# A change to a kernel

A Trainium2 kernel in raw Bass for eight cores. Each change is traced through the code before it is run; then its result is given, and at the end why.

## The inputs

From the reference program:

~~~python
D_MODEL = 1024
BATCH = 8
SEQ = 2048
DEPTH = 2
GRID_W = 64
CTX_LEN = 256
N_MIXERS = 2
N_HEADS = 16
HEAD_DIM = D_MODEL // N_HEADS
NA_KH = 8
NA_KW = 16
NA_QCB = NA_KW
NA_KCB = 2 * NA_KW
WA_KV_HEADS = 4
WA_GROUPS = N_HEADS // WA_KV_HEADS
WA_WINDOW = 128
WA_BLOCK = 128
D_FF = 2816
FFN_RES = 0.5
ROPE_BASE = 10000.0
N_MOD = 9
ALPHA = (2 * DEPTH) ** 0.25
BETA = (8 * DEPTH) ** -0.25
LN_EPS = 1e-5
NEG_INF = -1e30
N_NA_LAYERS = (DEPTH + 1) // 2
N_WA_LAYERS = DEPTH // 2
def setup_inputs(seed: int = 0) -> dict:
    key = jax.random.key(seed)
    ks = jax.random.split(key, 16)
    f32 = jnp.float32
    dq = N_HEADS * HEAD_DIM
    dkv = WA_KV_HEADS * HEAD_DIM
    def nrm(k, shape, s):
        return jax.random.normal(k, shape, f32) * s
    return {
        "x": nrm(ks[0], (BATCH, SEQ, D_MODEL), 1.0),
        "c": nrm(ks[1], (BATCH, D_MODEL), 1.0),
        "ctx": nrm(ks[2], (BATCH, CTX_LEN, D_MODEL), 1.0),
        "c_ctx": nrm(ks[3], (D_MODEL,), 1.0),
        "w_mod": nrm(ks[4], (DEPTH, D_MODEL, N_MOD * D_MODEL), 0.5 * D_MODEL ** -0.5),
        "b_mod": nrm(ks[5], (DEPTH, N_MOD * D_MODEL), 0.02),
        "ln_g": 1.0 + nrm(ks[6], (DEPTH, 3, D_MODEL), 0.02),
        "ln_b": nrm(ks[7], (DEPTH, 3, D_MODEL), 0.02),
        "ffn_w_in": nrm(ks[8], (DEPTH, 2, D_MODEL, 2 * D_FF), D_MODEL ** -0.5),
        "ffn_w_out": nrm(ks[9], (DEPTH, 2, D_FF, D_MODEL), BETA * D_FF ** -0.5),
        "na_w_qkv": nrm(ks[10], (N_NA_LAYERS, D_MODEL, 3 * dq), D_MODEL ** -0.5),
        "na_w_o": nrm(ks[11], (N_NA_LAYERS, dq, D_MODEL), BETA * dq ** -0.5),
        "na_rpb": nrm(ks[12], (N_NA_LAYERS, N_HEADS, 2 * NA_KH - 1, 2 * NA_KW - 1), 0.1),
        "wa_w_qkv": nrm(ks[13], (N_WA_LAYERS, D_MODEL, dq + 2 * dkv), D_MODEL ** -0.5),
        "wa_w_o": nrm(ks[14], (N_WA_LAYERS, dq, D_MODEL), BETA * dq ** -0.5),
        "wa_sinks": nrm(ks[15], (N_WA_LAYERS, N_HEADS), 0.5),
    }
~~~

## The kernel

This version passes the check below. Parts that the changes do not touch are left out, as marked.

~~~python
import itertools
import numpy as np
from contextlib import ExitStack
import concourse.bass as bass
import concourse.mybir as mybir
from concourse.bass_utils import run_bass_kernel_spmd
F32 = mybir.dt.float32
BF16 = mybir.dt.bfloat16
AF = mybir.ActivationFunctionType
ALU = mybir.AluOpType
D = 1024
KC = 8
S = 2048
CT = 256
T = S + CT
FF = 2816
NH = 16
GW = 64
ROWS = 32
DEPTH = 2
ALPHA = (2 * DEPTH) ** 0.25
LN_EPS = 1e-5
NEG = -1e30
SLOT = 2048
NSLOT = 9
LOOKAHEAD = 3
FC = 22
PART = 11
MODW = 256
NMOD = 9 * D // MODW
LPS = NMOD // 3
TILES = [(0, 512), (512, 512), (1024, 512), (1536, 512), (2048, 256)]
def rs_na(r):
    return min(max(r - 4, 0), ROWS - 8)
def tiles_of(l):
    if l == 0:
        return [(64 * r, 64 * rs_na(r), 512) for r in range(ROWS)] + [(S + 64 * i, 0, 0) for i in range(4)]
    out = []
    for i in range(16):
        lo, hi = max(i - 1, 0), min(i + 1, 15)
        out += [(128 * i, 128 * lo, 128 * (hi - lo + 1))] * 2
    return out
def key_blocks(k0, n):
    blocks = [[(n, 128, 16, 0)], [(n + 128, 128, 17, 0)]]
    ends = []
    k = k0
    while k < k0 + n:
        p = k % 128
        w_ = min(128 - p, k0 + n - k)
        (blocks.append if w_ == 128 else ends.extend)([(k - k0, w_, k // 128, p)])
        k += w_
    return blocks + [ends] if ends else blocks
def schedule():
    steps = []
# ... lines 55 to 60 left out
    def get(key):
        loads.append(key)
        steps.append(("get", len(loads) - 1))
        return len(loads) - 1
    def mod_step(count=1):
        for _ in range(count):
            if modq:
                l, i = modq.pop(0)
                steps.append(("mod", l, i, get(("mod", l, i))))
    def mod_ensure(l, ii, n=LPS):
        while modq and modq[0] < (l, LPS * ii + n):
            mod_step()
    def drip():
        if carry:
            steps.extend(carry.pop(0)[1])
    def before(t):
        while any(g[0] == t for g in carry):
            drip()
    def ln_groups(l, i, t, k, nxt):
        gs = [[("lnA", t, k)], [("lnB", t, k)]]
        for c in range(0, KC, 2):
            g = [("apply", l, i, t, k, c)]
            if nxt is not None and t in nxt[2]:
                g.append(("u", nxt[0], nxt[1], t, c))
            gs.append(g)
        if nxt is None:
            gs[-1].append(("store", t))
        return gs
# ... lines 89 to 113 left out
    def ffn(l, w, tiles, nxt):
        i = 0 if w == 0 else 2
        mod_ensure(l, i, 2 * LPS // 3 if (l, w) == (0, 0) else LPS)
        for part in range(2):
            j0 = PART * part
            def av(j, t, wi):
                before(t)
                steps.append(("av", j - j0, t, wi, t == tiles[-1]))
                drip()
# ... lines 123 to 149 left out
            wis = [get(("wout", l, w, j, min(2, j0 + PART - j))) for j in range(j0, j0 + PART, 2)]
            def out(t, c, last):
                bank = n_out[0] % 4 if part else 4 + n_out[0] % 4
                n_out[0] += 1
                steps.append(("out", l, i, c, t, PART, bank, wis, last))
# ... lines 155 to 160 left out
            mod_step()
    def na_fill(pr, bank, tabs):
        wi = get(("qkw", pr))
        for t in range(5):
# ... lines 165 to 170 left out
        wi = tabs[pr] = get(("vtb", pr))
        for t in range(5):
            b = bank()
            for half in range(2):
                steps.append(("pj", 0, "v", pr, t, half, b, wi, False))
                yield
    def wa_kfill(g, bank):
        wi = get(("kw", g))
        for t in range(8):
            b = bank()
            for half in range(2):
                steps.append(("pj", 1, "k", 2 * g, t, half, b, wi, False))
                yield
        steps.append(("pj", 1, "kc", 2 * g, 8, 1, bank(), wi, True))
        yield
    def wa_qfill(pr, bank):
        wi = get(("qw", pr))
        for t in range(8):
            b = bank()
            for half in range(2):
                steps.append(("pj", 1, "q", pr, t, half, b, wi, t == 7 and half == 1))
                yield
    def mod_fill(count):
        for _ in range(count):
            mod_step()
            yield
    def mixer(l, qtiles, nxt):
# ... lines 198 to 200 left out
        def first_bank():
            turn[0] += 1
            return turn[0] % 4
        def aux_bank():
            return 7
        if l == 0:
# ... lines 207 to 223 left out
        X, G = n_tile[0], n_group[0]
        def spread(g):
            pr, ii, q0, k0, n = tl[4 * g]
            steps.append(("bd", l, G + g, pr, q0, X + 4 * g))
        def scores(x):
            if x % 4 == 0 and x + 4 < len(tl):
                spread(x // 4 + 1)
            pr, ii, q0, k0, n = tl[x]
            steps.append(("S", l, X + x, pr, ii, q0, k0, n, tabs.get(pr), l == 0 and ii == per - 1))
        def turned(x):
            og = (x - 6) // 4 if x >= 6 and (x - 6) % 4 == 0 and (x - 6) // 4 < len(tl) // 4 else None
            if og is not None:
                opr, oq = tl[4 * og][0], tl[4 * og][2]
                og = (G + og, opr, oq)
            tile = tl[x] if x < len(tl) else None
            if tile or og:
                steps.append(("T", l, X + x, tile, og))
        def product(x):
            pr, ii, q0, k0, n = tl[x]
            steps.append(("PV", l, X + x, pr, k0, n))
            if x % 4 == 3:
                steps.append(("norm", l, X + x - 3, G + x // 4))
        kgen = [None]
# ... lines 247 to 250 left out
        for x in range(len(tl) + 7):
# ... lines 252 to 254 left out
            if x < len(tl):
                pr, ii = tl[x][:2]
                if ii == 0:
                    gens, pieces = [], 0
                    if pr < 7:
                        if l == 0:
                            gens, pieces = [mod_fill(2), na_fill(pr + 1, aux_bank, tabs)], 32
                        else:
                            if pr % 2 == 0:
                                kgen[0] = wa_kfill(pr // 2 + 1, aux_bank) if pr < 6 else iter(())
                            gens = [mod_fill(1), itertools.islice(kgen[0], 10), wa_qfill(pr + 1, aux_bank)]
                            pieces = 26
                    else:
                        gens, pieces = [mod_fill(4)], 4
                    fill = itertools.chain(*gens)
# ... lines 270 to 279 left out
        wo = [get(("wo", l, j)) for j in range(4)]
        def out(t, c, last):
            bank = n_out[0] % 4
            n_out[0] += 1
            steps.append(("out", l, 1, c, t, 0, bank, wo, last))
# ... lines 285 to 297 left out
    def __init__(self, e):
        self.e = e
        self.got = {}
    def wait_ge(self, s, value):
        if value > self.got.get(id(s), 0):
            self.got[id(s)] = value
            self.e.wait_ge(s, value)
def build_program():
    nc = bass.Bass("TRN2", target_bir_lowering=False, dynamic_dma_scratch_size=4096)
    def din(name, shape):
        return nc.dram_tensor(name, list(shape), F32, kind="ExternalInput").ap()
# ... lines 309 to 317 left out
    na_qk = din("na_w_qk", [8, 128, KC * 256])
    na_vt = din("na_w_v_tb", [8, 128, KC * 128 + 960])
    na_o = din("na_w_o", [D, D])
    wa_q = din("wa_w_q", [8, 128, KC * 256])
    wa_k = din("wa_w_k", [4, 128, KC * 256])
    wa_v = din("wa_w_v", [128, KC * 256])
    wa_o = din("wa_w_o", [D, D])
    wa_sk = din("wa_sk", [128, NH])
    rope_cs = din("rope_cs", [128, 8, 2, 256])
    consts = din("consts", [128, 3, 128])
    outT = nc.dram_tensor("outT", [D, S], F32, kind="ExternalOutput").ap()
    steps, loads = schedule()
    with ExitStack() as es:
        def sb(name, shape, dt):
            return es.enter_context(nc.sbuf_tensor(name, list(shape), dt))
        hT = sb("hT", [128, KC, T], F32)
        uT = sb("uT", [128, KC, T], BF16)
        ring = sb("ring", [128, NSLOT, SLOT], BF16)
        ARENA_N = (PART + 1) * T
        arena = sb("arena", [128, ARENA_N], BF16)
        work = sb("work", [128, 9216], BF16)
# ... lines 339 to 352 left out
        psum = es.enter_context(nc.psum_tensor("psum", [128, 8 * 512], F32))
        banks = [psum[:, 512 * i:512 * (i + 1)] for i in range(8)]
        ident, onesd = cst[:, 0, :], cst[:, 1, :]
        mask = cst[:, 2, :]
        def shaped(flat, shape):
            if len(shape) == 1:
                return flat
            names = " ".join(f"a{i}" for i in range(len(shape)))
            return flat.rearrange(f"p ({names}) -> p {names}", **{f"a{i}": int(n) for i, n in enumerate(shape)})
        def view(buf, off, shape, dt=BF16):
            n = int(np.prod(shape))
            if dt == F32:
                return shaped(buf[:, off:off + 2 * n].bitcast(F32), shape)
            return shaped(buf[:, off:off + n], shape)
        def ring_view(si, off, shape):
            return shaped(ring[:, si, off:off + int(np.prod(shape))], shape)
        gT = view(arena, 0, [PART, T])
        qO = view(arena, 0, [8, T])
        kT = view(arena, 8 * T, [2, T])
# ... lines 372 to 379 left out
        PTb = view(work, 1536, [2, 768])
        Osb = view(work, 3072, [2, 4, 64])
        qbd = view(work, 3584, [2, 4, 128])
        rope = view(work, 5120, [8, 2, 256])
        rot = view(arena, 0, [8, T // 2], F32)[:, 0:4, S // 2:T // 2]
        def turn_bank(x):
            b = banks[4 + x % 2].bitcast(BF16)
            return b[:, 0:768], b[:, 768:1024]
        def sem(name):
            return es.enter_context(nc.semaphore("s_" + name))
        s_init, s_cst, s_rope, s_outd = sem("init"), sem("cst"), sem("rope_in"), sem("outd")
# ... lines 391 to 395 left out
        s_av, s_sa, s_g, s_y, s_z = sem("av"), sem("sa"), sem("g"), sem("y"), sem("z")
        s_zq, s_st, s_mean, s_m2, s_var, s_lnv, s_rstd = (sem(n) for n in ("zq", "st", "mean", "m2", "var", "lnv", "rstd"))
        s_sub, s_mul, s_aff = sem("sub"), sem("mul"), sem("aff")
        s_bd, s_pj, s_pe, s_rm, s_rp, s_sk, s_zq0 = sem("bd"), sem("pj"), sem("pj_act"), sem("rope_mul"), sem("rope"), sem("sink"), sem("bd_zero")
        s_S, s_m, s_ex, s_T, s_ptd, s_pta = (sem(n) for n in ("scores", "max", "exp", "turned", "pt_dve", "pt_act"))
        s_half, s_pv, s_rc, s_nm, s_ota, s_otd = (sem(n) for n in ("half", "pv", "recip", "normed", "ot_act", "ot_dve"))
        def flat(wi, width):
            return ring[:, wi % NSLOT, 0:width]
        def load_dma(wi):
# ... lines 405 to 418 left out
            if key[0] == "vtb":
                return flat(wi, KC * 128 + 960), na_vt[key[1]]
            if key[0] == "qw":
                return flat(wi, KC * 256), wa_q[key[1]]
            if key[0] == "kw":
                return flat(wi, KC * 256), wa_k[key[1]]
            return flat(wi, KC * 256), wa_v
        def landed(wi):
            return 16 * (wi // NSLOT + 1)
        def turned_by_act(l, x):
            return x % 3 == 1 if l == 0 else x % 4 != 3
        def ln_col(l, i):
            return l * 3 + i + 1
        def u_engine(l, i, c):
            return "dve" if (l, i) == (0, 0) and c < 4 else "act" if (l, i) == (0, 0) and c < 6 else "pool"
# ... lines 434 to 437 left out
        def _(e):
# ... lines 439 to 441 left out
            e.dma_start(out=lnb_sb[:], in_=lnb).then_inc(s_init, 16)
            e.dma_start(out=sk_sb[:], in_=wa_sk).then_inc(s_init, 16)
            for t, (off, n) in enumerate(TILES):
                if t == 1:
# ... lines 446 to 460 left out
        INIT = 16 * 5
        @block.gpsimd
        def _(e):
            w = Waiter(e)
            e.dma_start(out=cst[:], in_=consts).then_inc(s_cst, 16)
            def load(wi):
                if wi < len(loads):
                    dst, src = load_dma(wi)
                    e.dma_start(out=dst, in_=src).then_inc(s_slot[wi % NSLOT], 16)
            for wi in range(LOOKAHEAD):
                load(wi)
# ... lines 472 to 474 left out
            for st in steps:
                if st[0] == "get":
                    wi = st[1] + LOOKAHEAD
                    if wi >= NSLOT:
                        w.wait_ge(*used[wi - NSLOT])
                    load(wi)
                elif st[0] == "mod":
# ... lines 482 to 491 left out
                            used[wi] = (s_y, n_y)
                elif st[0] == "pj":
                    n_pj += st[5] == 1
                    if st[5] == 1 and st[1] == 1 and st[2] in ("k", "q"):
                        n_rp += 1
                    elif st[5] == 1:
                        n_pe += 1
                    ready[st[1], st[2], st[3]] = (n_pe, n_rp)
                    if st[8]:
                        used[st[7]] = (s_pj, n_pj)
                elif st[0] == "zero":
                    if n_s:
                        w.wait_ge(s_S, n_s)
                    e.memset(qbd, 0.0).then_inc(s_zq0, 1)
                    n_zero += 1
                elif st[0] == "bd":
                    _, l, g, pr, q0, x0 = st
                    w.wait_ge(s_zq0, n_zero)
                    if n_s:
                        w.wait_ge(s_S, n_s)
                    w.wait_ge(s_pe, ready[l, "q", pr][0])
                    w.wait_ge(s_rp, ready[l, "q", pr][1])
                    for h in range(2):
                        p0 = 64 * h
# ... lines 516 to 518 left out
                        else:
                            m = e.tensor_copy(out=qbd[p0:p0 + 64, g % 2, h::2, :], in_=qv.rearrange("p (a b) -> p a b", a=2))
                    m.then_inc(s_bd, 1)
                elif st[0] == "S":
                    n_s += 1
                    if st[9]:
                        used[st[8]] = (s_S, n_s)
                elif st[0] == "rope":
                    w.wait_ge(s_aff, n_aff)
                    e.dma_start(out=rope, in_=rope_cs).then_inc(s_rope, 16)
                elif st[0] == "apply":
                    n_aff += 2
                elif st[0] == "u" and u_engine(st[1], st[2], st[4]) == "pool":
# ... lines 532 to 546 left out
        def _(e):
            w = Waiter(e)
            w.wait_ge(s_init, INIT)
            e.activation(out=scb[:], in_=ccs[:], func=AF.Silu).then_inc(s_scb, 1)
            z_at = {}
            n_av = n_z = n_stc = n_mul = n_var = 0
# ... lines 553 to 555 left out
            def exps(upto):
                while pend and pend[0][0] <= upto:
                    x, l, n, count = pend.pop(0)
                    extra = l
                    w.wait_ge(s_m, count)
                    if x - 2 in t_at:
                        w.wait_ge(s_T, t_at[x - 2])
                    base = 1024 * (x % 2)
                    e.activation(out=Pb[:, x % 2, 0:n + 256 + extra], in_=psum[:, base + 512 - n:base + 768 + extra], func=AF.Exp,
                                 scale=1.0, bias=nm[:, x % 8:x % 8 + 1], accum_out=sums[:, x % 8:x % 8 + 1]).then_inc(s_ex, 1)
            for st in steps:
# ... lines 567 to 593 left out
                elif st[0] == "sq":
# ... lines 595 to 600 left out
                    e.activation(out=zb[:, b, 0:n], in_=hT[:, c, off:off + n], func=AF.Copy)
                    e.activation(out=zq[:, b, 0:n], in_=hT[:, c, off:off + n], func=AF.Square).then_inc(s_zq, 1)
                    n_stc += 1
                elif st[0] == "lnA":
# ... lines 605 to 607 left out
                    w.wait_ge(s_st, KC * n_var)
                    e.activation(out=mean_sb[:, k, 0:n], in_=banks[4 + 2 * k][:, 0:n], func=AF.Copy).then_inc(s_mean, 1)
                elif st[0] == "lnB":
                    _, t, k = st
                    n = TILES[t][1]
                    w.wait_ge(s_zero, 1)
                    w.wait_ge(s_var, n_var)
                    e.activation(out=tmpA[:, k, 0:n], in_=tmpA[:, k, 0:n], func=AF.Ln, bias=eps_col[:, 0:1]).then_inc(s_lnv, 1)
                    w.wait_ge(s_lnv, n_var)
                    e.activation(out=tmpA[:, k, 0:n], in_=tmpA[:, k, 0:n], func=AF.Exp, scale=-0.5).then_inc(s_rstd, 1)
                elif st[0] == "apply":
                    _, l, i, t, k, c0 = st
# ... lines 620 to 627 left out
                elif st[0] == "pj":
                    _, l, kind, pr, t, half, b, wi, last = st
                    if half == 0:
                        continue
                    n_pj += 1
                    if l == 0 and kind in ("k", "q"):
                        off, n = TILES[t]
                        w.wait_ge(s_pj, n_pj)
                        dst = qO[:, pr, off:off + n] if kind == "q" else kT[:, pr % 2, off:off + n]
                        e.activation(out=dst, in_=banks[b][:, 0:n], func=AF.Copy, scale=0.125 if kind == "q" else 1.0).then_inc(s_pe, 1)
                    elif l == 0:
                        n = 4 if t < 4 else 2
                        w.wait_ge(s_pj, n_pj)
                        e.activation(out=Vn[:, pr % 2, 4 * t:4 * t + n, :].rearrange("p a b -> p (a b)"), in_=banks[b][:, 0:128 * n],
                                     func=AF.Copy).then_inc(s_pe, 1)
                    elif kind == "v":
                        w.wait_ge(s_pj, n_pj)
                        e.activation(out=Vw[:, 2 * t:2 * t + 2, :].rearrange("p a b -> p (a b)"), in_=banks[b][:, :],
                                     func=AF.Copy).then_inc(s_pe, 1)
                    elif kind == "kc":
                        w.wait_ge(s_pj, n_pj)
                        e.activation(out=kT[:, pr // 2 % 2, S:T], in_=banks[b][:, 0:256], func=AF.Copy, scale=0.125).then_inc(s_pe, 1)
                elif st[0] == "S":
                    _, l, x, pr, ii, q0, k0, n, wi, last = st
                    n_s += 1
                    pend.append((x, l, n, n_s))
                elif st[0] == "T":
# ... lines 655 to 657 left out
                    if tile:
                        exps(x)
                        if turned_by_act(l, x):
                            nb = 128 * len(key_blocks(tile[3], tile[4]))
                            w.wait_ge(s_T, n_t)
                            if x - 2 in t_at:
                                w.wait_ge(s_pv, n_pv_at[x - 2])
                            e.activation(out=PTb[:, x % 2, 0:nb], in_=turn_bank(x)[0][:, 0:nb], func=AF.Copy).then_inc(s_pta, 1)
                    if og and turned_by_act(l, x):
                        w.wait_ge(s_T, n_t)
                        e.activation(out=qO[:, og[1], og[2]:og[2] + 256], in_=turn_bank(x)[1], func=AF.Copy).then_inc(s_ota, 1)
                    if tile:
                        exps(x + 2)
        @block.vector
        def _(e):
# ... lines 673 to 675 left out
            for l in range(DEPTH):
                for i in range(3):
                    a = 1.0 if (l == DEPTH - 1 and i == 2) else ALPHA
                    e.tensor_scalar(out=lng_sb[:, l, i, :], in0=lng_sb[:, l, i, :], scalar1=a, scalar2=None,
                                    op0=ALU.mult).then_inc(s_lnsc, 1)
                    e.tensor_scalar(out=lnb_sb[:, l, i, :], in0=lnb_sb[:, l, i, :], scalar1=a, scalar2=None,
                                    op0=ALU.mult).then_inc(s_lnsc, 1)
# ... lines 683 to 687 left out
            for st in steps:
                if st[0] == "mod":
                    _, l, i, wi = st
                    NJ = MODW // 128
# ... lines 692 to 730 left out
                elif st[0] == "out":
# ... lines 732 to 744 left out
                    e.scalar_tensor_tensor(out=hv, in0=banks[bank][:, 0:n], scalar=Gcol[:, l, i, c, s_:s_ + 1],
                                           in1=hv, op0=ALU.mult, op1=ALU.add).then_inc(s_z, 1)
                elif st[0] == "lnA":
                    _, t, k = st
                    n = TILES[t][1]
                    n_m2 += 1
                    w.wait_ge(s_mean, n_m2)
                    e.tensor_tensor(out=tmpA[:, k, 0:n], in0=mean_sb[:, k, 0:n], in1=mean_sb[:, k, 0:n], op=ALU.mult).then_inc(s_m2, 1)
                    w.wait_ge(s_m2, n_m2)
                    w.wait_ge(s_st, KC * n_m2)
                    e.tensor_tensor(out=tmpA[:, k, 0:n], in0=banks[5 + 2 * k][:, 0:n], in1=tmpA[:, k, 0:n],
                                    op=ALU.subtract).then_inc(s_var, 1)
                elif st[0] == "apply":
# ... lines 758 to 763 left out
                    for c in (c0, c0 + 1):
                        hv = hT[:, c, off:off + n]
                        n_mul += 1
                        w.wait_ge(s_sub, n_mul)
                        e.tensor_tensor(out=hv, in0=hv, in1=tmpA[:, k, 0:n], op=ALU.mult).then_inc(s_mul, 1)
                    aff_at[t] = n_mul
                elif st[0] == "pj":
                    _, l, kind, pr, t, half, b, wi, last = st
                    if half == 0:
                        continue
                    n_pj += 1
                    if l == 1 and kind in ("k", "q"):
                        n_rp += 1
                        dst = qO[:, pr, 256 * t:256 * t + 256] if kind == "q" else kT[:, pr // 2 % 2, 256 * t:256 * t + 256]
                        w.wait_ge(s_rope, 16)
                        w.wait_ge(s_pj, n_pj)
                        w.wait_ge(s_rp, n_rp - 1)
                        e.tensor_tensor(out=rot, in0=banks[b].rearrange("p (a b) -> p a b", a=4),
                                        in1=rope[:, t, :, :].rearrange("p a (b c) -> p (a b) c", b=2), op=ALU.mult).then_inc(s_rm, 1)
                        w.wait_ge(s_rm, n_rp)
                        a, b_, k8 = (2, 0, 8.0) if kind == "q" else (0, 2, 0.125)
                        e.scalar_tensor_tensor(out=dst.rearrange("p (a b) -> p a b", a=2), in0=rot[:, a:a + 2, :], scalar=k8,
                                               in1=rot[:, b_:b_ + 2, :], op0=ALU.mult, op1=ALU.add).then_inc(s_rp, 1)
                elif st[0] == "S":
                    _, l, x, pr, ii, q0, k0, n, wi, last = st
                    n_s += 1
                    base = 1024 * (x % 2)
                    w.wait_ge(s_S, n_s)
                    if l == 1 and ii < 2:
                        e.tensor_copy(out=psum[:, base + 768:base + 769], in_=sk_sb[:, 2 * pr + ii:2 * pr + ii + 1]).then_inc(s_sk, 1)
                        n_sk += 1
                        w.wait_ge(s_sk, n_sk)
                    e.tensor_reduce(out=nm[:, x % 8:x % 8 + 1], in_=psum[:, base + 512 - n:base + 768 + l], axis=mybir.AxisListType.X,
                                    op=ALU.max, negate=True).then_inc(s_m, 1)
                elif st[0] == "T":
                    _, l, x, tile, og = st
# ... lines 800 to 807 left out
                    if og:
                        g, opr, oq = og
                        ot_t[g] = n_t
                        if not turned_by_act(l, x):
                            w.wait_ge(s_T, n_t)
                            e.tensor_copy(out=qO[:, opr, oq:oq + 256], in_=turn_bank(x)[1]).then_inc(s_otd, 1)
                elif st[0] == "norm":
                    _, l, x, g = st
# ... lines 816 to 832 left out
        def _(e):
            w = Waiter(e)
            emptied = [[] for _ in range(8)]
            def until_empty(*bs):
                for b in bs:
                    for s, v in emptied[b]:
                        w.wait_ge(s, v)
# ... lines 840 to 848 left out
            def until_u(t):
                w.wait_ge(s_ud, u_at[t][0])
                w.wait_ge(s_ua, u_at[t][1])
                w.wait_ge(s_up, u_at[t][2])
            def project(bank, off, w, of):
                for kc in range(KC):
                    m = e.matmul(banks[bank][:, 0:w], lhsT=of(kc), rhs=uT[:, kc, off:off + w], start=(kc == 0), stop=(kc == KC - 1))
                return m
            for st in steps:
# ... lines 858 to 929 left out
                elif st[0] == "pj":
                    _, l, kind, pr, t, half, b, wi, last = st
                    w.wait_ge(s_slot[wi % NSLOT], landed(wi))
                    until_u(min(t // 2, 4) if l == 1 else t)
                    if half == 0 or kind == "kc" or (l == 1 and kind == "v"):
                        until_empty(b)
                    if l == 0 and kind in ("k", "q"):
                        off, n = TILES[t]
                        wv = ring_view(wi % NSLOT, 0, [KC, 2, 128])
                        for kc in range(4 * half, 4 * half + 4):
                            m = e.matmul(banks[b][:, 0:n], lhsT=wv[:, kc, 0 if kind == "q" else 1, :], rhs=uT[:, kc, off:off + n],
                                         start=(kc == 0), stop=(kc == KC - 1))
                    elif l == 0:
                        wv = ring_view(wi % NSLOT, 0, [KC, 128])
# ... lines 944 to 953 left out
                                m = e.matmul(banks[b][:, 256 * j:256 * j + 256], lhsT=uT[:, kc, off:off + 128], rhs=wv[:, kc, :],
                                             start=(kc == 0), stop=(kc == KC - 1))
                    else:
                        wv = ring_view(wi % NSLOT, 0, [KC, 2, 128])
                        off = 256 * t
                        h = 0 if kind == "kc" else half
                        for kc in range(KC):
                            m = e.matmul(banks[b][:, 256 * h:256 * h + 256], lhsT=wv[:, kc, h, :], rhs=uT[:, kc, off:off + 256],
                                         start=(kc == 0), stop=(kc == KC - 1))
                    if half == 1:
                        m.then_inc(s_pj, 1)
                        if l == 1 and kind in ("k", "q"):
                            n_rp += 1
                            emptied[b] = [(s_rm, n_rp)]
                        else:
                            n_pe += 1
                            emptied[b] = [(s_pe, n_pe)]
                        ready[l, pr] = (n_pe, n_rp)
                elif st[0] == "S":
                    _, l, x, pr, ii, q0, k0, n, wi, last = st
                    b = 2 * (x % 2)
                    w.wait_ge(s_pe, ready[l, pr][0])
                    w.wait_ge(s_rp, ready[l, pr][1])
                    w.wait_ge(s_bd, n_bd[x - x % 4])
                    until_empty(b, b + 1)
                    kv = pr % 2 if l == 0 else pr // 2 % 2
# ... lines 980 to 1057 left out
def _host_tables(na_rpb, wa_sinks):
    kc = np.arange(64)[:, None]
    qc = np.arange(64)[None, :]
    ws = np.clip(qc - 8, 0, 48)
    valid = (kc >= ws) & (kc < ws + 16)
    coff = np.clip(kc - qc, -15, 15) + 15
    rpb = np.asarray(na_rpb[0], dtype=np.float32)
    tb = np.empty((2, 64, 8, 15, 64), np.float32)
    for hh in range(2):
        for e in range(15):
            g = rpb[hh::2][:, e][:, coff]
            g = np.where(valid[None], g, np.float32(NEG))
            tb[hh, :, :, e, :] = g.transpose(2, 0, 1)
    tb = tb.reshape(128, 8, 15 * 64)
    sk = np.asarray(wa_sinks[0], np.float32)
    wa_sk = np.broadcast_to(sk[None, :], (128, NH))
    ql = np.arange(128)[:, None]
    kl = np.arange(128)[None, :]
    lo = np.where(kl >= ql, np.float32(0), np.float32(NEG)).astype(np.float32)
    t = np.arange(S)
    rows = (t // GW).astype(np.float32)
    cols = (t % GW).astype(np.float32)
    inv = (np.float32(10000.0) ** (-np.arange(16, dtype=np.float32) / np.float32(16))).astype(np.float32)
    cs = np.empty((128, 2, S), np.float32)
    for p in range(128):
        d = p % 64
        pos = rows if d < 32 else cols
        ang = (pos * inv[d % 16]).astype(np.float32)
        cs[p, 0] = np.cos(ang)
        sn = np.sin(ang)
        cs[p, 1] = -sn if (d % 32) < 16 else sn
    perm = np.empty(64, np.int64)
    for d in range(64):
        perm[d] = d + 16 if (d % 32) < 16 else d - 16
    consts = np.zeros((128, 3, 128), np.float32)
    consts[:, 0, :] = np.eye(128, dtype=np.float32)
    consts[:, 1, :] = 1.0 / D
    consts[:, 2, :] = lo
    cs[:, 1] *= np.float32(0.125)
    cs = cs.reshape(128, 2, 8, 256).transpose(0, 2, 1, 3)
    return tb, wa_sk, cs, perm, consts
_CACHE = {}
def _prep_shared(c_ctx, w_mod, b_mod, ln_g, ln_b, ffn_w_in, ffn_w_out, na_w_qkv, na_w_o, na_rpb,
                 wa_w_qkv, wa_w_o, wa_sinks):
    f = lambda a: np.ascontiguousarray(np.asarray(a, dtype=np.float32))
    tb, wa_sk, cs, perm, consts = _host_tables(np.asarray(na_rpb), np.asarray(wa_sinks))
    wq = f(wa_w_qkv)[0]
    cols = np.concatenate([(h * 64 + perm) for h in range(NH)] + [D + g * 64 + perm for g in range(4)])
    wp = wq[:, cols]
    def by_pair(m):
        return m.reshape(KC, 128, 8, 128).transpose(2, 1, 0, 3)
    def by_group(m):
        g = m.reshape(KC, 128, 4, 1, 64)
        return np.concatenate([g, g], 3).reshape(KC, 128, 4, 128).transpose(2, 1, 0, 3)
    nq, nk, nv = (by_pair(f(na_w_qkv)[0][:, i * D:(i + 1) * D]) for i in range(3))
    sh = {
        "w_mod": f(np.asarray(w_mod).reshape(DEPTH, KC, 128, NMOD, MODW).transpose(0, 3, 2, 1, 4).reshape(DEPTH, NMOD, 128, KC * MODW)),
        "bmod": f(np.asarray(b_mod).reshape(DEPTH, 72, 128).transpose(2, 0, 1)),
        "lng": f(np.asarray(ln_g).reshape(DEPTH, 3, KC, 128).transpose(3, 0, 1, 2)),
        "lnb": f(np.asarray(ln_b).reshape(DEPTH, 3, KC, 128).transpose(3, 0, 1, 2)),
        "ffn_w_in": f(np.asarray(ffn_w_in).reshape(DEPTH, 2, KC, 128, 2, FC, 128).transpose(0, 1, 5, 3, 2, 4, 6)
                      .reshape(DEPTH, 2, FC, 128, KC * 256)),
        "ffn_w_out": f(ffn_w_out),
        "na_w_qk": f(np.stack([nq, nk], 3).reshape(8, 128, KC * 256)),
        "na_w_v_tb": f(np.concatenate([nv.reshape(8, 128, KC * 128), tb.transpose(1, 0, 2)], 2)),
        "na_w_o": f(na_w_o)[0],
        "wa_w_q": f(np.stack([by_pair(wq[:, 0:D]), by_pair(wp[:, 0:D])], 3).reshape(8, 128, KC * 256)),
        "wa_w_k": f(np.stack([by_group(wq[:, D:D + 256]), by_group(wp[:, D:D + 256])], 3).reshape(4, 128, KC * 256)),
        "wa_w_v": f(wq[:, D + 256:D + 512].reshape(KC, 128, 256).transpose(1, 0, 2).reshape(128, KC * 256)),
        "wa_w_o": f(wa_w_o)[0],
        "wa_sk": f(wa_sk),
        "rope_cs": f(cs),
        "consts": f(consts),
    }
    return sh
def run(inputs):
# ... lines 1134 to 1139 left out
    key = "nc"
    if key not in _CACHE:
        _CACHE[key] = build_program()
    nc = _CACHE[key]
    B = x.shape[0]
# ... lines 1145 to 1154 left out
    return np.stack([o.T for o in outs], 0)
def kernel(**inputs):
    out = run(inputs)
    return np.ascontiguousarray(out.astype(np.float32))
~~~

## The check

Each version is built for the chip and then run in the instruction-level simulator with its race detector on. The run must end, and the outputs must be finite and agree with the reference within bounds. A version can fail by a data race, a semaphore race, a deadlock, NaN or inf, wrong values, a read of memory that it has not written, or a refusal by the build. The simulator fills memory that was never written with NaN and refuses most reads of bytes that still belong to an earlier tile.

## Change 1, to the kernel above

~~~diff
--- before.py
+++ after.py
@@ -174,22 +174,21 @@
             for half in range(2):
                 steps.append(("pj", 0, "v", pr, t, half, b, wi, False))
                 yield
+    def turned_blocks(kind, pr, wi, bank):
+        for t in range(4):
+            b = bank()
+            for half in range(2):
+                steps.append(("pj", 1, kind, pr, t, half, b, wi, kind == "q" and t == 3 and half == 1))
+                yield
+            steps.append(("rot", kind, pr, t, b))
+            yield
     def wa_kfill(g, bank):
         wi = get(("kw", g))
-        for t in range(8):
-            b = bank()
-            for half in range(2):
-                steps.append(("pj", 1, "k", 2 * g, t, half, b, wi, False))
-                yield
-        steps.append(("pj", 1, "kc", 2 * g, 8, 1, bank(), wi, True))
+        yield from turned_blocks("k", 2 * g, wi, bank)
+        steps.append(("pj", 1, "kc", 2 * g, 4, 1, bank(), wi, True))
         yield
     def wa_qfill(pr, bank):
-        wi = get(("qw", pr))
-        for t in range(8):
-            b = bank()
-            for half in range(2):
-                steps.append(("pj", 1, "q", pr, t, half, b, wi, t == 7 and half == 1))
-                yield
+        yield from turned_blocks("q", pr, get(("qw", pr)), bank)
     def mod_fill(count):
         for _ in range(count):
             mod_step()
@@ -262,8 +261,8 @@
                         else:
                             if pr % 2 == 0:
                                 kgen[0] = wa_kfill(pr // 2 + 1, aux_bank) if pr < 6 else iter(())
-                            gens = [mod_fill(1), itertools.islice(kgen[0], 10), wa_qfill(pr + 1, aux_bank)]
-                            pieces = 26
+                            gens = [mod_fill(1), itertools.islice(kgen[0], 7), wa_qfill(pr + 1, aux_bank)]
+                            pieces = 20
                     else:
                         gens, pieces = [mod_fill(4)], 4
                     fill = itertools.chain(*gens)
@@ -318,12 +317,12 @@
     na_qk = din("na_w_qk", [8, 128, KC * 256])
     na_vt = din("na_w_v_tb", [8, 128, KC * 128 + 960])
     na_o = din("na_w_o", [D, D])
-    wa_q = din("wa_w_q", [8, 128, KC * 256])
-    wa_k = din("wa_w_k", [4, 128, KC * 256])
+    wa_q = din("wa_w_q", [8, 128, KC * 128])
+    wa_k = din("wa_w_k", [4, 128, KC * 128])
     wa_v = din("wa_w_v", [128, KC * 256])
     wa_o = din("wa_w_o", [D, D])
     wa_sk = din("wa_sk", [128, NH])
-    rope_cs = din("rope_cs", [128, 8, 2, 256])
+    rope_cs = din("rope_cs", [128, 128 + 2 * S])
     consts = din("consts", [128, 3, 128])
     outT = nc.dram_tensor("outT", [D, S], F32, kind="ExternalOutput").ap()
     steps, loads = schedule()
@@ -380,8 +379,9 @@
         PTb = view(work, 1536, [2, 768])
         Osb = view(work, 3072, [2, 4, 64])
         qbd = view(work, 3584, [2, 4, 128])
-        rope = view(work, 5120, [8, 2, 256])
-        rot = view(arena, 0, [8, T // 2], F32)[:, 0:4, S // 2:T // 2]
+        rope = view(work, 5120, [2, S])
+        partner = view(work, 4992, [128])
+        rot = view(arena, 0, [8, T // 2], F32)[:, :, S // 2:T // 2]
         def turn_bank(x):
             b = banks[4 + x % 2].bitcast(BF16)
             return b[:, 0:768], b[:, 768:1024]
@@ -396,7 +396,8 @@
         s_av, s_sa, s_g, s_y, s_z = sem("av"), sem("sa"), sem("g"), sem("y"), sem("z")
         s_zq, s_st, s_mean, s_m2, s_var, s_lnv, s_rstd = (sem(n) for n in ("zq", "st", "mean", "m2", "var", "lnv", "rstd"))
         s_sub, s_mul, s_aff = sem("sub"), sem("mul"), sem("aff")
-        s_bd, s_pj, s_pe, s_rm, s_rp, s_sk, s_zq0 = sem("bd"), sem("pj"), sem("pj_act"), sem("rope_mul"), sem("rope"), sem("sink"), sem("bd_zero")
+        s_bd, s_pj, s_pe, s_sk, s_zq0 = sem("bd"), sem("pj"), sem("pj_act"), sem("sink"), sem("bd_zero")
+        s_rt, s_rm, s_rc2, s_rp = sem("rope_turned"), sem("rope_sin"), sem("rope_cos"), sem("rope")
         s_S, s_m, s_ex, s_T, s_ptd, s_pta = (sem(n) for n in ("scores", "max", "exp", "turned", "pt_dve", "pt_act"))
         s_half, s_pv, s_rc, s_nm, s_ota, s_otd = (sem(n) for n in ("half", "pv", "recip", "normed", "ot_act", "ot_dve"))
         def flat(wi, width):
@@ -419,9 +420,9 @@
             if key[0] == "vtb":
                 return flat(wi, KC * 128 + 960), na_vt[key[1]]
             if key[0] == "qw":
-                return flat(wi, KC * 256), wa_q[key[1]]
+                return flat(wi, KC * 128), wa_q[key[1]]
             if key[0] == "kw":
-                return flat(wi, KC * 256), wa_k[key[1]]
+                return flat(wi, KC * 128), wa_k[key[1]]
             return flat(wi, KC * 256), wa_v
         def landed(wi):
             return 16 * (wi // NSLOT + 1)
@@ -492,13 +493,13 @@
                             used[wi] = (s_y, n_y)
                 elif st[0] == "pj":
                     n_pj += st[5] == 1
-                    if st[5] == 1 and st[1] == 1 and st[2] in ("k", "q"):
-                        n_rp += 1
-                    elif st[5] == 1:
-                        n_pe += 1
+                    n_pe += st[5] == 1
                     ready[st[1], st[2], st[3]] = (n_pe, n_rp)
                     if st[8]:
                         used[st[7]] = (s_pj, n_pj)
+                elif st[0] == "rot":
+                    n_rp += 1
+                    ready[1, st[1], st[2]] = (n_pe, n_rp)
                 elif st[0] == "zero":
                     if n_s:
                         w.wait_ge(s_S, n_s)
@@ -525,7 +526,7 @@
                         used[st[8]] = (s_S, n_s)
                 elif st[0] == "rope":
                     w.wait_ge(s_aff, n_aff)
-                    e.dma_start(out=rope, in_=rope_cs).then_inc(s_rope, 16)
+                    e.dma_start(out=view(work, 4992, [128 + 2 * S]), in_=rope_cs).then_inc(s_rope, 16)
                 elif st[0] == "apply":
                     n_aff += 2
                 elif st[0] == "u" and u_engine(st[1], st[2], st[4]) == "pool":
@@ -630,10 +631,10 @@
                     if half == 0:
                         continue
                     n_pj += 1
-                    if l == 0 and kind in ("k", "q"):
+                    if kind in ("k", "q"):
                         off, n = TILES[t]
                         w.wait_ge(s_pj, n_pj)
-                        dst = qO[:, pr, off:off + n] if kind == "q" else kT[:, pr % 2, off:off + n]
+                        dst = qO[:, pr, off:off + n] if kind == "q" else kT[:, (pr if l == 0 else pr // 2) % 2, off:off + n]
                         e.activation(out=dst, in_=banks[b][:, 0:n], func=AF.Copy, scale=0.125 if kind == "q" else 1.0).then_inc(s_pe, 1)
                     elif l == 0:
                         n = 4 if t < 4 else 2
@@ -646,7 +647,7 @@
                                      func=AF.Copy).then_inc(s_pe, 1)
                     elif kind == "kc":
                         w.wait_ge(s_pj, n_pj)
-                        e.activation(out=kT[:, pr // 2 % 2, S:T], in_=banks[b][:, 0:256], func=AF.Copy, scale=0.125).then_inc(s_pe, 1)
+                        e.activation(out=kT[:, pr // 2 % 2, S:T], in_=banks[b][:, 0:256], func=AF.Copy).then_inc(s_pe, 1)
                 elif st[0] == "S":
                     _, l, x, pr, ii, q0, k0, n, wi, last = st
                     n_s += 1
@@ -767,23 +768,20 @@
                         w.wait_ge(s_sub, n_mul)
                         e.tensor_tensor(out=hv, in0=hv, in1=tmpA[:, k, 0:n], op=ALU.mult).then_inc(s_mul, 1)
                     aff_at[t] = n_mul
-                elif st[0] == "pj":
-                    _, l, kind, pr, t, half, b, wi, last = st
-                    if half == 0:
-                        continue
-                    n_pj += 1
-                    if l == 1 and kind in ("k", "q"):
-                        n_rp += 1
-                        dst = qO[:, pr, 256 * t:256 * t + 256] if kind == "q" else kT[:, pr // 2 % 2, 256 * t:256 * t + 256]
-                        w.wait_ge(s_rope, 16)
-                        w.wait_ge(s_pj, n_pj)
-                        w.wait_ge(s_rp, n_rp - 1)
-                        e.tensor_tensor(out=rot, in0=banks[b].rearrange("p (a b) -> p a b", a=4),
-                                        in1=rope[:, t, :, :].rearrange("p a (b c) -> p (a b) c", b=2), op=ALU.mult).then_inc(s_rm, 1)
-                        w.wait_ge(s_rm, n_rp)
-                        a, b_, k8 = (2, 0, 8.0) if kind == "q" else (0, 2, 0.125)
-                        e.scalar_tensor_tensor(out=dst.rearrange("p (a b) -> p a b", a=2), in0=rot[:, a:a + 2, :], scalar=k8,
-                                               in1=rot[:, b_:b_ + 2, :], op0=ALU.mult, op1=ALU.add).then_inc(s_rp, 1)
+                elif st[0] == "rot":
+                    _, kind, pr, t, b = st
+                    n_rp += 1
+                    off = 512 * t
+                    dst = (qO[:, pr, off:off + 512] if kind == "q" else kT[:, pr // 2 % 2, off:off + 512]).rearrange("p (a b) -> p a b", a=4)
+                    cos, sin = (rope[:, i, off:off + 512].rearrange("p (a b) -> p a b", a=4) for i in range(2))
+                    w.wait_ge(s_rope, 16)
+                    w.wait_ge(s_rt, n_rp)
+                    w.wait_ge(s_rp, n_rp - 1)
+                    e.tensor_tensor(out=rot[:, 0:4, :], in0=banks[b].rearrange("p (a b) -> p a b", a=4), in1=sin, op=ALU.mult).then_inc(s_rm, 1)
+                    e.tensor_tensor(out=rot[:, 4:8, :], in0=dst, in1=cos, op=ALU.mult).then_inc(s_rc2, 1)
+                    w.wait_ge(s_rm, n_rp)
+                    w.wait_ge(s_rc2, n_rp)
+                    e.tensor_tensor(out=dst, in0=rot[:, 0:4, :], in1=rot[:, 4:8, :], op=ALU.add).then_inc(s_rp, 1)
                 elif st[0] == "S":
                     _, l, x, pr, ii, q0, k0, n, wi, last = st
                     n_s += 1
@@ -930,14 +928,14 @@
                 elif st[0] == "pj":
                     _, l, kind, pr, t, half, b, wi, last = st
                     w.wait_ge(s_slot[wi % NSLOT], landed(wi))
-                    until_u(min(t // 2, 4) if l == 1 else t)
+                    until_u(min(t // 2, 4) if l == 1 and kind == "v" else t)
                     if half == 0 or kind == "kc" or (l == 1 and kind == "v"):
                         until_empty(b)
-                    if l == 0 and kind in ("k", "q"):
+                    if kind in ("k", "q"):
                         off, n = TILES[t]
-                        wv = ring_view(wi % NSLOT, 0, [KC, 2, 128])
+                        wv = ring_view(wi % NSLOT, 0, [KC, 2, 128])[:, :, 0 if kind == "q" else 1] if l == 0 else ring_view(wi % NSLOT, 0, [KC, 128])
                         for kc in range(4 * half, 4 * half + 4):
-                            m = e.matmul(banks[b][:, 0:n], lhsT=wv[:, kc, 0 if kind == "q" else 1, :], rhs=uT[:, kc, off:off + n],
+                            m = e.matmul(banks[b][:, 0:n], lhsT=wv[:, kc, :], rhs=uT[:, kc, off:off + n],
                                          start=(kc == 0), stop=(kc == KC - 1))
                     elif l == 0:
                         wv = ring_view(wi % NSLOT, 0, [KC, 128])
@@ -954,21 +952,22 @@
                                 m = e.matmul(banks[b][:, 256 * j:256 * j + 256], lhsT=uT[:, kc, off:off + 128], rhs=wv[:, kc, :],
                                              start=(kc == 0), stop=(kc == KC - 1))
                     else:
-                        wv = ring_view(wi % NSLOT, 0, [KC, 2, 128])
-                        off = 256 * t
-                        h = 0 if kind == "kc" else half
+                        wv = ring_view(wi % NSLOT, 0, [KC, 128])
                         for kc in range(KC):
-                            m = e.matmul(banks[b][:, 256 * h:256 * h + 256], lhsT=wv[:, kc, h, :], rhs=uT[:, kc, off:off + 256],
-                                         start=(kc == 0), stop=(kc == KC - 1))
+                            m = e.matmul(banks[b][:, 0:256], lhsT=wv[:, kc, :], rhs=uT[:, kc, S:T], start=(kc == 0), stop=(kc == KC - 1))
                     if half == 1:
                         m.then_inc(s_pj, 1)
-                        if l == 1 and kind in ("k", "q"):
-                            n_rp += 1
-                            emptied[b] = [(s_rm, n_rp)]
-                        else:
-                            n_pe += 1
-                            emptied[b] = [(s_pe, n_pe)]
+                        n_pe += 1
+                        emptied[b] = [(s_pe, n_pe)]
                         ready[l, pr] = (n_pe, n_rp)
+                elif st[0] == "rot":
+                    _, kind, pr, t, b = st
+                    until_empty(b)
+                    v = qO[:, pr, 512 * t:512 * t + 512] if kind == "q" else kT[:, pr // 2 % 2, 512 * t:512 * t + 512]
+                    e.matmul(banks[b][:, 0:512], lhsT=partner, rhs=v, start=True, stop=True).then_inc(s_rt, 1)
+                    n_rp += 1
+                    emptied[b] = [(s_rm, n_rp)]
+                    ready[1, pr] = (n_pe, n_rp)
                 elif st[0] == "S":
                     _, l, x, pr, ii, q0, k0, n, wi, last = st
                     b = 2 * (x % 2)
@@ -1089,21 +1088,21 @@
     perm = np.empty(64, np.int64)
     for d in range(64):
         perm[d] = d + 16 if (d % 32) < 16 else d - 16
+    swap = np.zeros((128, 128), np.float32)
+    for p in range(128):
+        swap[64 * (p // 64) + perm[p % 64], p] = 1.0
+    cs = np.concatenate([swap, cs.reshape(128, 2 * S)], 1)
     consts = np.zeros((128, 3, 128), np.float32)
     consts[:, 0, :] = np.eye(128, dtype=np.float32)
     consts[:, 1, :] = 1.0 / D
     consts[:, 2, :] = lo
-    cs[:, 1] *= np.float32(0.125)
-    cs = cs.reshape(128, 2, 8, 256).transpose(0, 2, 1, 3)
-    return tb, wa_sk, cs, perm, consts
+    return tb, wa_sk, cs, consts
 _CACHE = {}
 def _prep_shared(c_ctx, w_mod, b_mod, ln_g, ln_b, ffn_w_in, ffn_w_out, na_w_qkv, na_w_o, na_rpb,
                  wa_w_qkv, wa_w_o, wa_sinks):
     f = lambda a: np.ascontiguousarray(np.asarray(a, dtype=np.float32))
-    tb, wa_sk, cs, perm, consts = _host_tables(np.asarray(na_rpb), np.asarray(wa_sinks))
+    tb, wa_sk, cs, consts = _host_tables(np.asarray(na_rpb), np.asarray(wa_sinks))
     wq = f(wa_w_qkv)[0]
-    cols = np.concatenate([(h * 64 + perm) for h in range(NH)] + [D + g * 64 + perm for g in range(4)])
-    wp = wq[:, cols]
     def by_pair(m):
         return m.reshape(KC, 128, 8, 128).transpose(2, 1, 0, 3)
     def by_group(m):
@@ -1121,8 +1120,8 @@
         "na_w_qk": f(np.stack([nq, nk], 3).reshape(8, 128, KC * 256)),
         "na_w_v_tb": f(np.concatenate([nv.reshape(8, 128, KC * 128), tb.transpose(1, 0, 2)], 2)),
         "na_w_o": f(na_w_o)[0],
-        "wa_w_q": f(np.stack([by_pair(wq[:, 0:D]), by_pair(wp[:, 0:D])], 3).reshape(8, 128, KC * 256)),
-        "wa_w_k": f(np.stack([by_group(wq[:, D:D + 256]), by_group(wp[:, D:D + 256])], 3).reshape(4, 128, KC * 256)),
+        "wa_w_q": f(by_pair(wq[:, 0:D]).reshape(8, 128, KC * 128)),
+        "wa_w_k": f(by_group(wq[:, D:D + 256]).reshape(4, 128, KC * 128)),
         "wa_w_v": f(wq[:, D + 256:D + 512].reshape(KC, 128, 256).transpose(1, 0, 2).reshape(128, KC * 256)),
         "wa_w_o": f(wa_w_o)[0],
         "wa_sk": f(wa_sk),
~~~

### Trace

1. The diff, hunk by hunk.
 - Schedule: `turned_blocks` gives, for each of 4 tiles of 512, two `pj` pieces and a `("rot", ...)` step. `wa_kfill` and `wa_qfill` use it, and `kc` moves to t=4.
 - Mixer fill: `islice(kgen[0], 10)` becomes 7, and pieces goes from 26 to 20.
 - Inputs: `wa_q` and `wa_k` halve, and `rope_cs` becomes [128, 128+4096].
 - Views: `rope` becomes [2, S], `partner` is new at work 4992, and `rot` takes 8 rows of 128.
 - Semaphores: `s_rt` and `s_rc2` are new.
 - Pool: counts for `pj` and `rot`, and one DMA over work 4992..9216.
 - ACT: evacuates l=1 q/k to qO/kT, and `kc` loses its 0.125.
 - DVE: sin product, cos product, add.
 - PE: `pj` splits kc in halves, and `rot` multiplies by `partner`.
 - Host: a swap matrix, no permuted weights, and no 0.125 on sin.

2. Arithmetic of the rotation. The old q was 8·(sin/8)·(permuted projection) + cos·(projection)/8, in effect. The old form was `rot[a]*k8 + rot[b_]` with a=2 (sin/8 times 8) plus cos, on weights laid out as q and permuted q. For q that gives sin·p + cos·q, unscaled; for k it gives 0.125·cos·k + sin/8·p, which is scaled. Now q takes 0.125 in the ACT copy and k takes 1.0, and `kc` takes no scale either. The product q·k is the same for both main and context keys. `swap[64*(p//64)+perm[p%64], p] = 1` used as lhsT gives out[p] = v[perm(p)], which is the permuted head. The values agree.

3. Space of the views. `rope` is 2·2048 = 4096 elements at 5120, ending at 9216, the end of `work`. `partner` covers 4992..5120. `qbd` covers 3584 + 1024, ending at 4608, so those two do not meet. The one DMA covers 128 + 4096 = 4224 elements from 4992, which is the host's concatenated width. `rot` in F32 columns 1024..1152 of 8 rows is bf16 columns 2048..2304 of the qO rows, the context columns, which layer 1 queries (positions below 2048) do not use. Does DVE's write there meet FFN reads of `gT`? DVE waits `s_rt`, incremented by a later matmul on PE; the Trainium skill's page on TensorE states that matmuls start and complete in program order. That closes it.

4. Bank and q/k ordering of one rot, first trip. `pj` half 1 increments `s_pj` and sets `emptied[b] = [(s_pe, n_pe)]`. ACT waits `s_pj`, copies bank to `dst`, and increments `s_pe`. PE's `rot` calls `until_empty(b)`, so it waits for that copy: the bank is free and `v` is written. The matmul then increments `s_rt`. DVE waits `s_rt` to n_rp, reads the bank and `dst`, waits `s_rm` and `s_rc2`, then writes `dst`. Its reuse of `rot` waits `s_rp` at n_rp-1. The next user of the bank waits `s_rm`. This chain is sound for q, k and bank.

5. Counters. Pool adds n_pe for every half-1 `pj` and n_rp for each `rot`; `ready[1, kind, pr]` is refreshed by `rot`, so `bd` waits for the rotated q. PE's `ready[1, pr]` is likewise refreshed. ACT increments `s_pe` once for every half-1 `pj`, l=1 q and k now included. The counts match.

6. `partner`: who writes it, and does PE wait for it? The only writer is the pool's `e.dma_start(out=view(work, 4992, [128 + 2 * S]), in_=rope_cs).then_inc(s_rope, 16)`. The PE reader is `e.matmul(banks[b][:, 0:512], lhsT=partner, rhs=v, ...)`. Before it stands only `until_empty(b)`, which waits `s_pe`, an ACT count. ACT's path waits `s_pj`, from PE itself. The `s_rope` wait is `w.wait_ge(s_rope, 16)` in DVE's `rot` branch, followed there by `w.wait_ge(s_rt, n_rp)`, so DVE's wait stands beside the PE matmul rather than in front of it.

7. Could something else reach PE for the first rot? The weight wait is `s_slot[wi % NSLOT]`, another DMA's semaphore, and with LOOKAHEAD = 3 a weight's load is issued three gets before its own get. It does not name the rope transfer. The Trainium skill's DMA page says nothing orders DMAs across the engines and that the ordering an author has is the completion semaphore. In the old code PE never read `work` above 5120 for rope, so no unchanged line needed such a wait, and the diff adds none. From the second rot of a bank on, `s_rm` carries DVE's `s_rope` wait to PE; the first rot stays unordered with the DMA's write. This is a data race on work 4992..5120, whatever the timing. Mixer's prologue (partly left out) only places the steps.

8. The fill split. One k generator yields 3 pieces a tile: (pj0, pj1, rot)·4 + kc = 13. `islice(..., 7)` stops after pieces 0..5 (tiles 0 and 1) and piece 6, which is tile 2 half 0: kc 0..3 with start, in bank 7, since `aux_bank` returns 7 always. Then `wa_qfill` runs and starts its own t=0 half 0 in bank 7 with `start=(kc == 0)`. The old split of 10 of 17 ended on a whole tile.

9. The consequence at the next pair. The generator resumes with k tile 2 half 1: kc 4..7, start False, no `until_empty`. Its first four terms were overwritten, and, as the Trainium skill's PSUM page says, a matmul without `first_mm` adds where bits are set, so it may add onto the last q rotation result in bank 7. Columns 1024..1536 of kT for groups 1 to 3 come out wrong. This is finite. Is that half-1 write also a race with DVE's read of the q rot? The scores of pair pr+1 wait `s_rp` via `ready[l, pr]` on PE beforehand, provided they are issued first, so that is probably ordered.

10. Forecast. Two faults stand: PE's unordered read of `partner`, met at the first key rotation in layer 1, and the lost half-sum in bank 7, met later. The race detector should meet the first before any output is compared, so a data race is the likelier report.

Verdict before the run: it fails with a data race (chance of passing: 2 in 100).

### Result

The version failed with a data race.

~~~text
RaceCondition: Single-core race (core 0)
READ(work) without proper synchronization with prior op WRITE(work) that updates s_rope_in to 16, but this READ only waited on s_rope_in >= 0. The prior op is SDMA packets on SWDGE queue 0 (qPoolDynamic) engines 0,1,2,3,4,5,6,7,8,9,10,11,12,13,14,15 (#197 on engine 0).
Prior Instruction I-992 :  PL DMACopy out=[dt.bfloat16@work_set+4992:[[9216, 128], [1, 4224]]] in=[dt.float32@rope_cs_set:[[4224, 128], [1, 4224]]] queue=qPoolDynamic mode=Copy oob_is_err=True cce_op=AluOpType.bypass single_packet=False ant_dge_precooked=False  update:S[s_rope_in]+=16
Current Instruction I-30948 :  PE Matmult out=[dt.float32@psum_set+1024:[[4096, 128], [1, 512]]] in=[dt.bfloat16@arena_set+18432:[[27648, 128], [1, 512]], dt.bfloat16@work_set+4992:[[9216, 128], [1, 128]]] start_tensor_calc=True stop_tensor_calc=True tile_size=(128, 128) tile_position=(0, 0)  update:S[s_rope_turned]++1
~~~

## Trying a fix

Steps 6 and 7 found this: DMA I-992 updates `s_rope_in` to 16, while Matmult I-30948, reading `partner` at work+4992 and kT at arena+18432 (8·2304), waited only for 0. PE needs its own wait. Steps 8 and 9's split tile needs whole-tile cuts of 6 and 7.

~~~diff
--- before.py
+++ after.py
@@ -262,5 +262,5 @@
                             if pr % 2 == 0:
                                 kgen[0] = wa_kfill(pr // 2 + 1, aux_bank) if pr < 6 else iter(())
-                            gens = [mod_fill(1), itertools.islice(kgen[0], 7), wa_qfill(pr + 1, aux_bank)]
+                            gens = [mod_fill(1), itertools.islice(kgen[0], 6 + pr % 2), wa_qfill(pr + 1, aux_bank)]
                             pieces = 20
                     else:
@@ -965,4 +965,5 @@
                     until_empty(b)
                     v = qO[:, pr, 512 * t:512 * t + 512] if kind == "q" else kT[:, pr // 2 % 2, 512 * t:512 * t + 512]
+                    w.wait_ge(s_rope, 16)
                     e.matmul(banks[b][:, 0:512], lhsT=partner, rhs=v, start=True, stop=True).then_inc(s_rt, 1)
                     n_rp += 1
~~~

PE reads `partner` only after the full count of 16, which DVE already awaited, so no new deadlock is expected. Even pairs take key tiles 0 and 1 in 6 pieces, odd pairs up to 5 take tiles 2 and 3 and `kc` in 7, leaving no sum open in bank 7. The totals are 19 and 20, within `pieces`. The main risk is a left-out user of work 4992..5120 or left-out pacing code. Chance of passing: 86 in 100.

The patched version passed the check.

The run confirms that the patched version passes, though it was not run on a chip. The patch cures both faults and gives up no part of the change. The two hunks ran together, so neither is proven alone. "The totals are 19 and 20" and "Even pairs take key tiles 0 and 1" miss pair 6: its `iter(())` gives no key piece, so its total is 13, still within `pieces`.

## Why change 1 failed

Rule, from the message and the Trainium skill's DMA page: a DMA's data has landed for a reader once its full semaphore count is waited for, by that reader or by something it then waits on. Before the change only DVE read the table, behind its own wait. A chip is exposed too: engines run independently, so a late table would give wrong rotations; how often was not run.

For the split sum, from the Trainium skill's PSUM page: an open sum's bank must take no other `start` in the sum's quadrants, whichever columns that `start` writes, because it clears the written-bits of the whole bank there. The old split at 10 ended on a whole tile.

The trace in hindsight. The forecast was right and by the real cause. Steps 6 and 7 decided it.

Step 2 is false where it says "cos·(projection)/8": the old q was 8·(sin/8)·permuted + cos·q, unscaled, as the step itself says two sentences later ("For q that gives sin·p + cos·q, unscaled").

The second fault, in step 8, recounts correctly from the code. The claim that bank 7 still held the last q rotation rests on left-out lines, because a `mod` step may come in between and its bank is not printed. The patched version does not have it: `6 + pr % 2` takes 6, then 7. Its wrong values were not run. Step 9's race question rested on left-out issue order and stays open.

To carry over. When a change gives an engine a new operand loaded by DMA, check that this engine itself waits for that DMA's semaphore, or for something that follows such a wait, before its first read. A wait on an engine downstream of that read does not count.
